# A change to a kernel

A Trainium2 kernel in Tile. Each change is traced through the code before it is run; then its result is given, and at the end why.

## The inputs

From the reference program:

~~~python
D_MODEL = 2048
BATCH = 1
SEQ = 256
DEPTH = 1
GRID_W = 64
CTX_LEN = 256
HEAD_DIM = 128
F_GROUPS = 4
F_W = F_GROUPS * HEAD_DIM
NA_HEADS = 8
NA_W = NA_HEADS * HEAD_DIM
NA_KH = 8
NA_KW = 16
C_GROUPS = 4
C_W = C_GROUPS * HEAD_DIM
CHUNK = 128
D_FF = 5632
CONV_W = 3
EPS = 1e-6
NEG_INF = -1e30
OFF_F = 0
OFF_Q = OFF_F + F_W
OFF_K = OFF_Q + NA_W
OFF_V = OFF_K + NA_W
OFF_C = OFF_V + NA_W
OFF_GATE = OFF_C + 2 * C_W
IN_W = OFF_GATE + 3 * D_MODEL
kernel_name = "hybrid_fourier_natten_gmlp_dit_block"
_first_inputs = setup_inputs
_narrow_inputs = setup_inputs
~~~

The reference program's inputs, by name, type and shape:

~~~text
x: float32 [1, 256, 2048]
c: float32 [1, 2048]
ctx: float32 [1, 256, 2048]
c_ctx: float32 [2048]
ada_w: float32 [1, 2048, 12288]
ada_b: float32 [1, 12288]
norm1_w: float32 [1, 2048]
norm2_w: float32 [1, 2048]
w_in: float32 [1, 2048, 10752]
na_rpb: float32 [1, 8, 15, 31]
gmlp_norm_w: float32 [1, 512]
gmlp_ws: float32 [1, 4, 128, 128]
gmlp_bs: float32 [1, 4, 128]
w_f_out: float32 [1, 512, 2048]
w_na_out: float32 [1, 1024, 2048]
w_c_out: float32 [1, 512, 2048]
w_o: float32 [1, 2048, 2048]
ffn_up: float32 [1, 2048, 11264]
ffn_conv_w: float32 [1, 3, 5632]
ffn_conv_b: float32 [1, 5632]
ffn_down: float32 [1, 5632, 2048]
final_norm_w: float32 [2048]
~~~

## The kernel

This version passes the check below.

~~~python
from contextlib import ExitStack
import concourse.bass as bass
import concourse.tile as tile
from concourse import mybir
from concourse._compat import with_exitstack
from concourse.masks import make_identity
F32 = mybir.dt.float32
F32R = mybir.dt.float32r
AF = mybir.ActivationFunctionType
ALU = mybir.AluOpType
AX = mybir.AxisListType
PSUM = bass.MemoryType.PSUM
P = 128
D = 2048
KT = D // P
T = 256
NT = T // P
NH = 8
FF = 5632
FT = FF // P
CH = [12, 12, 10, 10]
RAWN = 3072
NRAW = 336
NB = D // 512
EPS = 1e-6
KH = 6
RAW_BUFS = 3
WK_BUFS = 3
T2K = 9
HID_BUFS = 15
AHEAD = 3
SCALE = float(P) ** -0.5
@with_exitstack
def block_kernel(ctx: ExitStack, tc: tile.TileContext, a: dict):
    nc = tc.nc
    act, dve, pe = nc.scalar, nc.vector, nc.tensor
    const = ctx.enter_context(tc.tile_pool(name="const", bufs=1))
    rawp = ctx.enter_context(tc.tile_pool(name="rawp", bufs=RAW_BUFS))
    spl = ctx.enter_context(tc.tile_pool(name="spl", bufs=3))
    tmp = ctx.enter_context(tc.tile_pool(name="tmp", bufs=T2K))
    small = ctx.enter_context(tc.tile_pool(name="small", bufs=4))
    ps = ctx.enter_context(tc.tile_pool(name="ps", bufs=8, space=PSUM))
    def psum():
        return ps.tile([P, 512], F32, name="ps_t", tag="ps")
    def t2k():
        return tmp.tile([P, 512], F32, name="t2k", tag="t2k")
    def t1k():
        return tmp.tile([P, T], F32, name="t1k", tag="t1k", bufs=4)
    stream = a["stream"]
    cur = {"raw": None, "n": 0, "off": RAWN}
    def chunk(n, *key):
        if cur["off"] + n > RAWN:
            cur["raw"] = rawp.tile([P, RAWN], F32, name="raw", tag="raw")
            nc.sync.dma_start(cur["raw"], a["w"][cur["n"]])
            cur["n"] += 1
            cur["off"] = 0
        o = cur["off"]
        cur["off"] += n
        stream.append((cur["n"] - 1, o, n) + key)
        return cur["raw"][:, o:o + n]
    def split(src, hi, lo):
        act.copy(hi, src)
        dve.tensor_tensor(lo, src, hi.bitcast(F32), op=ALU.subtract)
    def split_w(src, n):
        hi = spl.tile([P, 1024], F32R, name="whi", tag="whi")
        lo = spl.tile([P, 1024], F32R, name="wlo", tag="wlo")
        split(src, hi[:, :n], lo[:, :n])
        return hi, lo
    def mm3(out, l_hi, l_lo, r_hi, r_lo, start, stop):
        pe.matmul(out, l_hi, r_hi, start=start, stop=False)
        pe.matmul(out, l_hi, r_lo, start=False, stop=False)
        pe.matmul(out, l_lo, r_hi, start=False, stop=stop)
    ident = const.tile([P, P], F32, name="ident")
    make_identity(nc, ident)
    ones = const.tile([P, P], F32, name="ones")
    nc.gpsimd.memset(ones, 1.0)
    eps = const.tile([P, 1], F32, name="eps")
    nc.gpsimd.memset(eps, EPS)
    def load_const(name, shape):
        t = const.tile(shape, F32, name=name + "_sb")
        nc.gpsimd.dma_start(t, a[name])
        return t
    cc = load_const("cc", [P, KT, 2])
    sel = load_const("sel", [4, 2])
    adab = load_const("adab", [P, 4, KT, 2])
    nw = load_const("nw", [P, 2, KT, 2])
    convs = load_const("convs", [P, FT, 4])
    bst = load_const("bst", [P, 4])
    sc = const.tile([P, KT, 2], F32, name="sc")
    act.activation(sc, cc, AF.Silu)
    cst = const.tile([P, KT, 4], F32R, name="cst")
    act.copy(cst[:, :, 0:2], sc)
    dve.tensor_tensor(cst[:, :, 2:4], sc, cst[:, :, 0:2].bitcast(F32), op=ALU.subtract)
    rb_pool = ctx.enter_context(tc.tile_pool(name="rb", bufs=1, side="left"))
    rb_hi = rb_pool.tile([P, KT, T], F32R, name="rb_hi")
    rb_lo = rb_pool.tile([P, KT, T], F32R, name="rb_lo")
    ra_stack = ExitStack()
    ra_pool = ra_stack.enter_context(tc.tile_pool(name="ra", bufs=1, side="right"))
    ra_hi = ra_pool.tile([P, KT, T], F32R, name="ra_hi")
    ra_lo = ra_pool.tile([P, KT, T], F32R, name="ra_lo")
    x_stack = ExitStack()
    xp = x_stack.enter_context(tc.tile_pool(name="xp", bufs=1))
    xs = xp.tile([P, KT, 512], F32, name="xs")
    for i in range(4):
        nc.sync.dma_start(xs[:, 4 * i:4 * i + 4, :], a["xct"][:, 4 * i:4 * i + 4, :])
    ssq = psum()
    for k in range(KT):
        sq = t2k()
        act.activation(sq, xs[:, k, :], AF.Square)
        pe.matmul(ssq, ones, sq, start=(k == 0), stop=(k == KT - 1))
    rstd_x = xp.tile([P, 512], F32, name="rstd_x")
    act.activation(rstd_x, ssq, AF.Sqrt, bias=eps, scale=1.0 / D)
    dve.reciprocal(rstd_x, rstd_x)
    wkp = x_stack.enter_context(tc.tile_pool(name="wkp", bufs=WK_BUFS))
    kps = [psum() for _ in range(KH)]
    halves = ((ra_hi, ra_lo), (rb_hi, rb_lo))
    for g in range(8):
        pm = psum()
        for c in range(8):
            hi, lo = split_w(chunk(1024, "ada_e", g, c), 1024)
            for j in range(2):
                kk = c * 2 + j
                pe.matmul(pm[0:4], cst[:, kk, :], hi[:, j * 512:(j + 1) * 512], start=(kk == 0), stop=False)
                pe.matmul(pm[0:4], cst[:, kk, :], lo[:, j * 512:(j + 1) * 512], start=False, stop=(kk == KT - 1))
        rows = t2k()
        act.copy(rows[0:4], pm[0:4])
        pc = psum()
        for j in range(4):
            pe.matmul(pc[:, 2 * j:2 * j + 2], rows[0:4, j * P:(j + 1) * P], sel, start=True, stop=True)
        mod = small.tile([P, 8], F32, name="mod", tag="mod")
        ks = slice(2 * g, 2 * g + 2)
        dve.tensor_tensor(mod[:, 0:4], pc[:, 0:4], adab[:, 0, ks, :].rearrange("p k b -> p (k b)"), op=ALU.add)
        dve.tensor_tensor(mod[:, 4:8], pc[:, 4:8], adab[:, 1, ks, :].rearrange("p k b -> p (k b)"), op=ALU.add)
        dve.scalar_tensor_tensor(mod[:, 4:8], mod[:, 4:8], 1.0, nw[:, 0, ks, :].rearrange("p k b -> p (k b)"),
                                 op0=ALU.add, op1=ALU.mult)
        for j in range(2):
            k = 2 * g + j
            xn = t2k()
            dve.tensor_tensor(xn, xs[:, k, :], rstd_x, op=ALU.mult)
            h = t2k()
            for s, (r_hi, r_lo) in enumerate(halves):
                act.activation(h[:, s * T:(s + 1) * T], xn[:, s * T:(s + 1) * T], AF.Identity,
                               bias=mod[:, 2 * j + s:2 * j + s + 1], scale=mod[:, 4 + 2 * j + s:5 + 2 * j + s])
                split(h[:, s * T:(s + 1) * T], r_hi[:, k, :], r_lo[:, k, :])
            hi = wkp.tile([P, KH * P], F32R, name="wk_hi", tag="wk_hi")
            lo = wkp.tile([P, KH * P], F32R, name="wk_lo", tag="wk_lo")
            split(chunk(KH * P, "wk6", k), hi, lo)
            for h_ in range(KH):
                for s, (r_hi, r_lo) in enumerate(halves):
                    out = kps[h_][:, s * T:(s + 1) * T]
                    st = (k == 0 and s == 0)
                    en = (k == KT - 1 and s == 1)
                    w_hi = hi[:, h_ * P:(h_ + 1) * P]
                    w_lo = lo[:, h_ * P:(h_ + 1) * P]
                    pe.matmul(out, w_hi, r_hi[:, k, :], start=st, stop=False, skip_group_check=True)
                    pe.matmul(out, w_hi, r_lo[:, k, :], start=False, stop=False, skip_group_check=True)
                    pe.matmul(out, w_lo, r_hi[:, k, :], start=False, stop=en, skip_group_check=True)
    x_stack.close()
    att_stack = ExitStack()
    attp = att_stack.enter_context(tc.tile_pool(name="attp", bufs=1, side="left"))
    kT = attp.tile([P, NH, 512], F32, name="kT")
    v = attp.tile([P, 4, NH * P], F32, name="v")
    for h_ in range(KH):
        act.copy(kT[:, h_, :], kps[h_])
    dft_n = attp.tile([P, NT, 512], F32, name="dft_n")
    nc.gpsimd.dma_start(dft_n, a["dft_n"])
    dft_h = attp.tile([P, 2, P], F32, name="dft_h")
    nc.gpsimd.dma_start(dft_h, a["dft_h"])
    gnw = attp.tile([P, 512], F32, name="gnw")
    nc.gpsimd.dma_start(gnw, a["gnw"])
    wst = attp.tile([P, 4, P], F32, name="wst")
    nc.gpsimd.dma_start(wst, a["wst"])
    streams = ((ra_hi, ra_lo), (rb_hi, rb_lo))
    bg = {"jobs": [], "every": 2, "count": 0}
    def weights(n, *key):
        hi, lo = split_w(chunk(n, *key), n)
        bg["count"] += 1
        if bg["jobs"] and bg["count"] % bg["every"] == 0:
            try:
                next(bg["jobs"][0])
            except StopIteration:
                bg["jobs"].pop(0)
        return hi, lo
    def finish_bg():
        for job in bg["jobs"]:
            for _ in job:
                pass
        bg["jobs"] = []
    def proj_b(key, ncol, strs, evac):
        nt = ncol // P
        outs = [[psum() for _ in strs] for _ in range(nt)]
        step = 1024 // ncol
        for c in range(KT // step):
            hi, lo = weights(1024, *key, c)
            for kk in range(step):
                k = c * step + kk
                for j in range(nt):
                    o = kk * ncol + j * P
                    for s, (r_hi, r_lo) in enumerate(strs):
                        mm3(outs[j][s][:, 0:T], hi[:, o:o + P], lo[:, o:o + P], r_hi[:, k, :], r_lo[:, k, :],
                            k == 0, k == KT - 1)
        for j in range(nt):
            for s in range(len(strs)):
                evac(j, s, outs[j][s])
    def proj_a(key, nk, lhs, ntt, evac):
        outs = [psum() for _ in range(ntt)]
        for c in range(nk // 2):
            hi, lo = weights(1024, *key, c)
            for kk in range(2):
                k = 2 * c + kk
                for t in range(ntt):
                    l_hi, l_lo = lhs(k, t)
                    mm3(outs[t], l_hi, l_lo, hi[:, kk * 512:(kk + 1) * 512], lo[:, kk * 512:(kk + 1) * 512],
                        k == 0, k == nk - 1)
        for t in range(ntt):
            evac(t, outs[t])
    def lhs_of(hi, lo):
        return lambda k, t: (hi[:, k, t * P:(t + 1) * P], lo[:, k, t * P:(t + 1) * P])
    lhs_h = lhs_of(ra_hi, ra_lo)
    lhs_hc = lhs_of(rb_hi, rb_lo)
    def lhs_all(k, t):
        return lhs_h(k, t) if t < NT else lhs_hc(k, t - NT)
    def ev_k(j, s, o):
        act.copy(kT[:, KH + j, s * T:(s + 1) * T], o[:, 0:T])
    def ada_sum(blk):
        acc = tmp.tile([P, 512], F32, name="acc", tag="acc", bufs=2)
        for c in range(8):
            w = chunk(1024, "ada_l", blk, c)
            for kk in range(2):
                k = c * 2 + kk
                if k == 0:
                    dve.tensor_scalar(acc, w[:, 0:512], sc[:, 0, 0:1], None, op0=ALU.mult)
                else:
                    dve.scalar_tensor_tensor(acc, w[:, kk * 512:(kk + 1) * 512], sc[:, k, 0:1], acc,
                                             op0=ALU.mult, op1=ALU.add)
            if c < 7:
                yield None
        yield acc
    def ada_row(dst, blk, brow):
        for acc in ada_sum(blk):
            if acc is None:
                yield
        br = t2k()[0:1]
        nc.gpsimd.dma_start(br, a["adab_rows"][brow])
        o = psum()
        pe.matmul(o, ones, acc, start=True, stop=False)
        pe.matmul(o, ones[0:1, :], br, start=False, stop=True)
        act.copy(dst(), o)
        yield
    mod2 = const.tile([P, 2, KT], F32, name="mod2")
    def ada_col(which, blk, b):
        for acc in ada_sum(blk):
            if acc is None:
                yield
        o = psum()
        for j in range(4):
            pe.matmul(o[:, j:j + 1], acc[:, j * P:(j + 1) * P], ones[:, 0:1], start=True, stop=True)
        dst = mod2[:, which, 4 * b:4 * b + 4]
        dve.tensor_tensor(dst, o[:, 0:4], adab[:, 2 + which, 4 * b:4 * b + 4, 0], op=ALU.add)
        if which == 1:
            dve.scalar_tensor_tensor(dst, dst, 1.0, nw[:, 1, 4 * b:4 * b + 4, 0], op0=ALU.add, op1=ALU.mult)
        yield
    gt = {}
    for b in range(NB):
        bg["jobs"].append(ada_col(0, 4 + b, b))
    for b in range(NB):
        bg["jobs"].append(ada_col(1, 8 + b, b))
    for b in range(NB):
        bg["jobs"].append(ada_row(lambda b=b: gt["g1"][:, b * 512:(b + 1) * 512], b, b))
    proj_b(("wk2",), 2 * P, streams, ev_k)
    for nb in range(2):
        def ev_v(t, o, nb=nb):
            act.copy(v[:, t, nb * 512:(nb + 1) * 512], o)
        proj_a(("wv", nb), KT, lhs_all, 4, ev_v)
    qT = None
    for h_ in range(NH):
        if h_ % 2 == 0:
            qT = attp.tile([P, 2, T], F32, name="qT", tag="qT", bufs=2)
            def ev_q(j, s, o, qT=qT):
                act.activation(qT[:, j, :], o[:, 0:T], AF.Copy, scale=SCALE)
            proj_b(("wq", h_ // 2), 2 * P, streams[0:1], ev_q)
        pT = [t2k() for _ in range(NT)]
        for t in range(NT):
            bias = t1k()
            nc.gpsimd.dma_start(bias, a["bias"][h_, t])
            s_ = psum()
            pe.matmul(s_, qT[:, h_ % 2, t * P:(t + 1) * P], kT[:, h_, :], start=True, stop=True)
            dve.tensor_tensor(s_[:, 0:T], s_[:, 0:T], bias, op=ALU.add)
            nmax = small.tile([P, 1], F32, name="nmax", tag="nmax")
            dve.reduce_max(nmax, s_, axis=AX.X, negate=True)
            e = t2k()
            den = small.tile([P, 1], F32, name="den", tag="den")
            act.activation(e, s_, AF.Exp, bias=nmax, scale=1.0, accum_out=den)
            dve.reciprocal(den, den)
            dve.tensor_scalar(e, e, den, None, op0=ALU.mult)
            tp = psum()
            for j in range(4):
                pe.transpose(tp[:, j * P:(j + 1) * P], e[:, j * P:(j + 1) * P], ident)
            dve.tensor_copy(pT[t], tp)
        o = psum()
        for t in range(NT):
            for j in range(4):
                pe.matmul(o[:, t * P:(t + 1) * P], v[:, j, h_ * P:(h_ + 1) * P], pT[t][:, j * P:(j + 1) * P],
                          start=(j == 0), stop=(j == 3))
        split(o[:, 0:T], rb_hi[:, 4 + h_, :], rb_lo[:, 4 + h_, :])
    f_sb = [None, None]
    def ev_f(t, o):
        f_sb[t] = t2k()
        act.copy(f_sb[t], o)
    proj_a(("wf",), KT, lhs_h, NT, ev_f)
    for g in range(4):
        o = psum()
        for t in range(NT):
            pe.matmul(o, f_sb[t][:, g * P:(g + 1) * P], dft_n[:, t, :], start=(t == 0), stop=(t == NT - 1))
        ab = t2k()
        act.copy(ab, o)
        y = psum()
        pe.matmul(y[:, 0:T], dft_h[:, 0, :], ab[:, 0:T], start=True, stop=False)
        pe.matmul(y[:, 0:T], dft_h[:, 1, :], ab[:, T:2 * T], start=False, stop=True)
        split(y[:, 0:T], rb_hi[:, g, :], rb_lo[:, g, :])
    u = [None, None]
    vz = [None, None]
    def ev_u(t, o):
        u[t] = t2k()
        act.activation(u[t], o, AF.Gelu)
    def ev_vz(t, o):
        vz[t] = t2k()
        act.activation(vz[t], o, AF.Gelu)
    proj_a(("wz", 1), KT, lhs_h, NT, ev_vz)
    proj_a(("wz", 0), KT, lhs_h, NT, ev_u)
    for t in range(NT):
        st = small.tile([P, 4, 6], F32, name="st", tag="st")
        ag = small.tile([P, 4, 2], F32, name="ag", tag="ag")
        sd = small.tile([P, 4], F32, name="sd", tag="sd")
        for g in range(4):
            dve.bn_stats(st[:, g, :], vz[t][:, g * P:(g + 1) * P])
            dve.bn_aggr(ag[:, g, :], st[:, g, :])
        act.activation(sd, ag[:, :, 1], AF.Sqrt, bias=eps, scale=1.0)
        dve.reciprocal(sd, sd)
        for g in range(4):
            dve.tensor_scalar(vz[t][:, g * P:(g + 1) * P], vz[t][:, g * P:(g + 1) * P], ag[:, g, 0:1], sd[:, g:g + 1],
                              op0=ALU.subtract, op1=ALU.mult)
        dve.tensor_tensor(vz[t], vz[t], gnw, op=ALU.mult)
        sp = psum()
        for g in range(4):
            pe.matmul(sp[:, g * P:(g + 1) * P], wst[:, g, :], vz[t][:, g * P:(g + 1) * P], start=True, stop=True)
        for g in range(4):
            dve.scalar_tensor_tensor(u[t][:, g * P:(g + 1) * P], sp[:, g * P:(g + 1) * P], bst[:, g:g + 1],
                                     u[t][:, g * P:(g + 1) * P], op0=ALU.add, op1=ALU.mult)
        tp = psum()
        for g in range(4):
            pe.transpose(tp[:, g * P:(g + 1) * P], u[t][:, g * P:(g + 1) * P], ident)
        split(tp.rearrange("p (g t) -> p g t", g=4), rb_hi[:, 12:16, t * P:(t + 1) * P], rb_lo[:, 12:16, t * P:(t + 1) * P])
    att_stack.close()
    g1_stack = ExitStack()
    g1p = g1_stack.enter_context(tc.tile_pool(name="g1p", bufs=1, side="left"))
    g1 = gt["g1"] = g1p.tile([P, D], F32, name="g1")
    m_stack = ExitStack()
    mp = m_stack.enter_context(tc.tile_pool(name="mp", bufs=1, side="left"))
    m_hi = mp.tile([P, KT, T], F32R, name="m_hi")
    m_lo = mp.tile([P, KT, T], F32R, name="m_lo")
    lhs_b = lhs_of(rb_hi, rb_lo)
    for nb in range(NB):
        gate = {}
        for br in range(3):
            def ev_g(t, o, br=br):
                gate[br, t] = t2k()
                act.activation(gate[br, t], o, AF.Sigmoid)
            proj_a(("wg", nb, br), KT, lhs_h, NT, ev_g)
            base, n = ((0, 4), (4, 8), (12, 4))[br]
            def ev_b(t, o, br=br):
                dve.tensor_tensor(gate[br, t], gate[br, t], o, op=ALU.mult)
                if br > 0:
                    dve.tensor_tensor(gate[0, t], gate[0, t], gate[br, t], op=ALU.add)
            proj_a(("wbr", nb, br), n, lambda k, t, base=base: lhs_b(base + k, t), NT, ev_b)
        for t in range(NT):
            tp = psum()
            for j in range(4):
                pe.transpose(tp[:, j * P:(j + 1) * P], gate[0, t][:, j * P:(j + 1) * P], ident)
            split(tp.rearrange("p (g t) -> p g t", g=4), m_hi[:, 4 * nb:4 * nb + 4, t * P:(t + 1) * P],
                  m_lo[:, 4 * nb:4 * nb + 4, t * P:(t + 1) * P])
    ra_stack.close()
    fp = ctx.enter_context(tc.tile_pool(name="fp", bufs=1, side="right"))
    x2 = fp.tile([P, NT, D], F32, name="x2")
    nc.sync.dma_start(x2, a["x_tok"])
    ss2 = fp.tile([P, NT, NB], F32, name="ss2")
    lhs_m = lhs_of(m_hi, m_lo)
    for nb in range(NB):
        def ev_o(t, o, nb=nb):
            cs = slice(nb * 512, (nb + 1) * 512)
            w = t2k()
            dve.tensor_tensor(w, o, g1[:, cs], op=ALU.mult)
            dve.tensor_tensor(x2[:, t, cs], x2[:, t, cs], w, op=ALU.add)
            act.activation(w, x2[:, t, cs], AF.Square, accum_out=ss2[:, t, nb:nb + 1])
        proj_a(("wo", nb), KT, lhs_m, NT, ev_o)
    finish_bg()
    m_stack.close()
    g1_stack.close()
    def rstd_of(parts):
        r = small.tile([P, 1], F32, name="rstd", tag="rstd")
        dve.reduce_sum(r, parts, axis=AX.X)
        act.activation(r, r, AF.Sqrt, bias=eps, scale=1.0 / D)
        dve.reciprocal(r, r)
        return r
    rs = [rstd_of(ss2[:, t, :]) for t in range(NT)]
    for b in range(NB):
        xn = [t2k() for _ in range(NT)]
        for t in range(NT):
            dve.tensor_scalar(xn[t], x2[:, t, b * 512:(b + 1) * 512], rs[t], None, op0=ALU.mult)
        for jj in range(2):
            tp = psum()
            for j in range(2):
                for t in range(NT):
                    pe.transpose(tp[:, j * T + t * P:j * T + (t + 1) * P],
                                 xn[t][:, (2 * jj + j) * P:(2 * jj + j + 1) * P], ident)
            for j in range(2):
                k = 4 * b + 2 * jj + j
                h2 = t1k()
                dve.tensor_scalar(h2, tp[:, j * T:(j + 1) * T], mod2[:, 1, k:k + 1], mod2[:, 0, k:k + 1],
                                  op0=ALU.mult, op1=ALU.add)
                split(h2, rb_hi[:, k, :], rb_lo[:, k, :])
    g2 = fp.tile([P, D], F32, name="g2")
    hidp = ctx.enter_context(tc.tile_pool(name="hidp", bufs=HID_BUFS, side="left"))
    for b in range(NB):
        bg["jobs"].append(ada_row(lambda b=b: g2[:, b * 512:(b + 1) * 512], 12 + b, 4 + b))
    hids = [[] for _ in CH]
    def up(c, i0, i1):
        hid = hids[c]
        for i in range(i0, i1):
            ft = sum(CH[:c]) + i
            outs = [psum(), psum()]
            for q in range(4):
                hi, lo = weights(1024, "wup", ft, q)
                for kk in range(4):
                    k = 4 * q + kk
                    for j in range(2):
                        o = kk * 256 + j * P
                        mm3(outs[j][:, 0:T], hi[:, o:o + P], lo[:, o:o + P], rb_hi[:, k, :], rb_lo[:, k, :],
                            k == 0, k == KT - 1)
            pa, pg = outs
            y = t1k()
            act.activation(y, pa[:, 0:T], AF.Identity, bias=convs[:, ft, 3:4], scale=convs[:, ft, 1:2])
            dve.scalar_tensor_tensor(y[:, 1:T], pa[:, 0:T - 1], convs[:, ft, 0:1], y[:, 1:T], op0=ALU.mult, op1=ALU.add)
            dve.scalar_tensor_tensor(y[:, 0:T - 1], pa[:, 1:T], convs[:, ft, 2:3], y[:, 0:T - 1], op0=ALU.mult, op1=ALU.add)
            act.activation(y, y, AF.Silu)
            dve.tensor_tensor(y, y, pg[:, 0:T], op=ALU.mult)
            h_hi = hidp.tile([P, T], F32R, name="hid_hi", tag="hid_hi")
            h_lo = hidp.tile([P, T], F32R, name="hid_lo", tag="hid_lo")
            split(y, h_hi, h_lo)
            hid.append((h_hi, h_lo))
    fin = fp.tile([P, NT, NB], F32, name="fin")
    def down(c, hid):
        n = CH[c]
        last = c == len(CH) - 1
        def lhs(k, t):
            return hid[k][0][:, t * P:(t + 1) * P], hid[k][1][:, t * P:(t + 1) * P]
        for nb in range(NB):
            def ev_d(t, o, nb=nb):
                cs = slice(nb * 512, (nb + 1) * 512)
                w = t2k()
                dve.tensor_tensor(w, o, g2[:, cs], op=ALU.mult)
                dve.tensor_tensor(x2[:, t, cs], x2[:, t, cs], w, op=ALU.add)
                if last:
                    act.activation(w, x2[:, t, cs], AF.Square, accum_out=fin[:, t, nb:nb + 1])
            proj_a(("wdn", sum(CH[:c]), nb), n, lhs, NT, ev_d)
    bg["every"] = 2
    up(0, 0, CH[0])
    finish_bg()
    for c in range(len(CH)):
        if c + 1 < len(CH):
            up(c + 1, 0, AHEAD)
        down(c, hids[c])
        if c + 1 < len(CH):
            up(c + 1, AHEAD, CH[c + 1])
    fnw = rawp.tile([P, RAWN], F32, name="raw", tag="raw")
    nc.sync.dma_start(fnw[:, 0:D], a["fnw"])
    assert cur["n"] <= NRAW, cur["n"]
    rf = [rstd_of(fin[:, t, :]) for t in range(NT)]
    for t in range(NT):
        for nb in range(NB):
            cs = slice(nb * 512, (nb + 1) * 512)
            o = t2k()
            dve.scalar_tensor_tensor(o, x2[:, t, cs], rf[t], fnw[:, cs], op0=ALU.mult, op1=ALU.mult)
            nc.sync.dma_start(a["out"][t * P:(t + 1) * P, cs], o)
def _host_layout(inp):
    import numpy as np
    f32 = np.float32
    A = {}
    g = {k: np.asarray(v) for k, v in inp.items()}
    def chan(w, n=KT):
        return w.reshape(n, P).T
    def kblk(w):
        K = w.shape[0] // P
        return w.reshape(K, P, -1).transpose(1, 0, 2).reshape(P, -1)
    x, ctx = g["x"][0], g["ctx"][0]
    xt = x.T.reshape(KT, P, T).transpose(1, 0, 2)
    ct = ctx.T.reshape(KT, P, T).transpose(1, 0, 2)
    A["xct"] = np.concatenate([xt, ct], axis=2)
    A["x_tok"] = x.reshape(NT, P, D).transpose(1, 0, 2)
    A["cc"] = np.stack([chan(g["c"][0]), chan(g["c_ctx"])], axis=2)
    A["sel"] = np.array([[1, 0], [0, 1], [1, 0], [0, 1]], f32)
    ab = g["ada_b"][0].reshape(6, D)
    A["adab"] = np.stack([np.stack([chan(ab[i])] * 2, axis=2) for i in (0, 1, 3, 4)], axis=1)
    A["adab_rows"] = np.concatenate([ab[2].reshape(NB, 1, 512), ab[5].reshape(NB, 1, 512)], axis=0)
    A["nw"] = np.stack([np.stack([chan(w)] * 2, axis=2) for w in (g["norm1_w"][0], g["norm2_w"][0])], axis=1)
    cw, cb = g["ffn_conv_w"][0], g["ffn_conv_b"][0]
    A["convs"] = np.stack([chan(cw[0], FT), chan(cw[1], FT), chan(cw[2], FT), chan(cb, FT)], axis=2)
    A["bst"] = g["gmlp_bs"][0].T
    A["wst"] = g["gmlp_ws"][0].transpose(2, 0, 1)
    A["gnw"] = np.broadcast_to(g["gmlp_norm_w"][0], (P, 512))
    A["fnw"] = np.broadcast_to(g["final_norm_w"], (P, D))
    n = np.arange(T)
    an = 2 * np.pi * ((n[:, None] * n[None, :]) % T) / T
    dn = np.concatenate([np.cos(an), np.sin(an)], axis=1) * float(T) ** -0.5
    A["dft_n"] = dn.astype(f32).reshape(NT, P, 512).transpose(1, 0, 2)
    n = np.arange(P)
    ah = 2 * np.pi * ((n[:, None] * n[None, :]) % P) / P
    A["dft_h"] = np.stack([np.cos(ah), -np.sin(ah)], axis=1) * float(P) ** -0.5
    rpb = g["na_rpb"][0]
    col = np.arange(64)
    cs = np.clip(col - 8, 0, 48)
    inside = (col[None, :] >= cs[:, None]) & (col[None, :] < cs[:, None] + 16)
    dc = np.clip(col[None, :] - col[:, None] + 15, 0, 30)
    r = np.arange(4)
    dr = r[None, :] - r[:, None] + 7
    b = rpb[:, dr[:, None, :, None], dc[None, :, None, :]]
    b = np.where(inside[None, None, :, None, :], b, f32(-1e30))
    A["bias"] = b.reshape(NH, NT, P, T)
    return {k: np.ascontiguousarray(v, dtype=f32) for k, v in A.items()}
def _host_stream(inp, stream):
    import numpy as np
    g = {k: np.asarray(v) for k, v in inp.items()}
    ada, w_in, up, down, wo = (g[k][0] for k in ("ada_w", "w_in", "ffn_up", "ffn_down", "w_o"))
    branch = [g[k][0] for k in ("w_f_out", "w_na_out", "w_c_out")]
    def take(w, k0, nk, c0, nc_):
        return w[k0 * P:(k0 + nk) * P, c0:c0 + nc_].reshape(nk, P, nc_).transpose(1, 0, 2)
    def two(w, k0, nk, c0, c1, nc_):
        return np.stack([take(w, k0, nk, c0, nc_), take(w, k0, nk, c1, nc_)], axis=2)
    def piece(name, *i):
        if name == "ada_e":
            return two(ada, 2 * i[1], 2, 256 * i[0], D + 256 * i[0], 256)
        if name == "ada_l":
            return take(ada, 2 * i[1], 2, 2 * D + 512 * i[0], 512)
        if name == "wk6":
            return take(w_in, i[0], 1, 1536, KH * P)
        if name == "wk2":
            return take(w_in, 4 * i[0], 4, 1536 + KH * P, 256)
        if name == "wq":
            return take(w_in, 4 * i[1], 4, 512 + 256 * i[0], 256)
        if name == "wv":
            return take(w_in, 2 * i[1], 2, 2560 + 512 * i[0], 512)
        if name == "wf":
            return take(w_in, 2 * i[0], 2, 0, 512)
        if name == "wz":
            return take(w_in, 2 * i[1], 2, 3584 + 512 * i[0], 512)
        if name == "wg":
            return take(w_in, 2 * i[2], 2, 4608 + D * i[1] + 512 * i[0], 512)
        if name == "wbr":
            return take(branch[i[1]], 2 * i[2], 2, 512 * i[0], 512)
        if name == "wo":
            return take(wo, 2 * i[1], 2, 512 * i[0], 512)
        if name == "wup":
            return two(up, 4 * i[1], 4, P * i[0], FF + P * i[0], P)
        if name == "wdn":
            return take(down, i[0] + 2 * i[2], 2, 512 * i[1], 512)
        raise KeyError(name)
    w = np.zeros((NRAW, P, RAWN), np.float32)
    for raw, off, n, *key in stream:
        w[raw, :, off:off + n] = piece(*key).reshape(P, n)
    return w
def kernel(**inputs):
    import concourse.bacc as _bacc
    from concourse.bass_utils import run_bass_kernel_spmd as _run
    arrays = _host_layout(inputs)
    nc = _bacc.Bacc("TRN2", target_bir_lowering=False, num_devices=1)
    aps, feed = {}, {}
    for name, arr in arrays.items():
        feed[f"in_{name}"] = arr
        aps[name] = nc.dram_tensor(f"in_{name}", arr.shape, F32, kind="ExternalInput").ap()
    aps["out"] = nc.dram_tensor("out_dram", (T, D), F32, kind="ExternalOutput").ap()
    aps["w"] = nc.dram_tensor("in_w", (NRAW, P, RAWN), F32, kind="ExternalInput").ap()
    aps["stream"] = []
    with tile.TileContext(nc) as tc:
        block_kernel(tc, aps)
    feed["in_w"] = _host_stream(inputs, aps["stream"])
    r = _run(nc, [feed], core_ids=[0])
    return r.results[0]["out_dram"].reshape(1, T, D)
~~~

## The check

Each version is built for the chip and then run in the instruction-level simulator with its race detector on. The run must end, and the outputs must be finite and agree with the reference within bounds. A version can fail by a data race, a semaphore race, a deadlock, NaN or inf, wrong values, a read of memory that it has not written, or a refusal by the build. The simulator fills memory that was never written with NaN and refuses most reads of bytes that still belong to an earlier tile. Tile gives a tile its slot at its first write; tiles of one tag take their slots in the order in which the code first writes them, while other ready work may be reordered; a deadlock over slots is found when the kernel is built.

## Change 1, to the kernel above

~~~diff
--- before.py
+++ after.py
@@ -26,7 +26,12 @@
 KH = 6
 RAW_BUFS = 3
 WK_BUFS = 3
-T2K = 9
+T2K = 6
+T1K = 3
+A2K = 4
+ACC = 3
+MISC = 2
+ATT_STEP = 2
 HID_BUFS = 15
 AHEAD = 3
 SCALE = float(P) ** -0.5
@@ -39,13 +44,19 @@
     spl = ctx.enter_context(tc.tile_pool(name="spl", bufs=3))
     tmp = ctx.enter_context(tc.tile_pool(name="tmp", bufs=T2K))
     small = ctx.enter_context(tc.tile_pool(name="small", bufs=4))
-    ps = ctx.enter_context(tc.tile_pool(name="ps", bufs=8, space=PSUM))
-    def psum():
-        return ps.tile([P, 512], F32, name="ps_t", tag="ps")
+    pp = {}
+    def psum_phase(name, **bufs):
+        if pp:
+            pp["stack"].close()
+        pp["stack"] = ExitStack()
+        pp["pool"] = pp["stack"].enter_context(tc.tile_pool(name="ps_" + name, bufs=1, space=PSUM))
+        pp["bufs"] = bufs
+    def psum(tag="acc"):
+        return pp["pool"].tile([P, 512], F32, name="ps_" + tag, tag=tag, bufs=pp["bufs"][tag])
     def t2k():
         return tmp.tile([P, 512], F32, name="t2k", tag="t2k")
-    def t1k():
-        return tmp.tile([P, T], F32, name="t1k", tag="t1k", bufs=4)
+    def t1k(tag="t1k", bufs=T1K):
+        return tmp.tile([P, T], F32, name=tag, tag=tag, bufs=bufs)
     stream = a["stream"]
     cur = {"raw": None, "n": 0, "off": RAWN}
     def chunk(n, *key):
@@ -103,7 +114,8 @@
     xs = xp.tile([P, KT, 512], F32, name="xs")
     for i in range(4):
         nc.sync.dma_start(xs[:, 4 * i:4 * i + 4, :], a["xct"][:, 4 * i:4 * i + 4, :])
-    ssq = psum()
+    psum_phase("in", acc=KH, misc=8 - KH)
+    ssq = psum("misc")
     for k in range(KT):
         sq = t2k()
         act.activation(sq, xs[:, k, :], AF.Square)
@@ -115,7 +127,7 @@
     kps = [psum() for _ in range(KH)]
     halves = ((ra_hi, ra_lo), (rb_hi, rb_lo))
     for g in range(8):
-        pm = psum()
+        pm = psum("misc")
         for c in range(8):
             hi, lo = split_w(chunk(1024, "ada_e", g, c), 1024)
             for j in range(2):
@@ -124,7 +136,7 @@
                 pe.matmul(pm[0:4], cst[:, kk, :], lo[:, j * 512:(j + 1) * 512], start=False, stop=(kk == KT - 1))
         rows = t2k()
         act.copy(rows[0:4], pm[0:4])
-        pc = psum()
+        pc = psum("misc")
         for j in range(4):
             pe.matmul(pc[:, 2 * j:2 * j + 2], rows[0:4, j * P:(j + 1) * P], sel, start=True, stop=True)
         mod = small.tile([P, 8], F32, name="mod", tag="mod")
@@ -162,6 +174,7 @@
     v = attp.tile([P, 4, NH * P], F32, name="v")
     for h_ in range(KH):
         act.copy(kT[:, h_, :], kps[h_])
+    psum_phase("mix", acc=ACC, misc=MISC, att=8 - ACC - MISC)
     dft_n = attp.tile([P, NT, 512], F32, name="dft_n")
     nc.gpsimd.dma_start(dft_n, a["dft_n"])
     dft_h = attp.tile([P, 2, P], F32, name="dft_h")
@@ -171,10 +184,16 @@
     wst = attp.tile([P, 4, P], F32, name="wst")
     nc.gpsimd.dma_start(wst, a["wst"])
     streams = ((ra_hi, ra_lo), (rb_hi, rb_lo))
-    bg = {"jobs": [], "every": 2, "count": 0}
+    bg = {"jobs": [], "jobs2": [], "every": 2, "count": 0}
     def weights(n, *key):
         hi, lo = split_w(chunk(n, *key), n)
         bg["count"] += 1
+        for _ in range(ATT_STEP):
+            if bg["jobs2"]:
+                try:
+                    next(bg["jobs2"][0])
+                except StopIteration:
+                    bg["jobs2"].pop(0)
         if bg["jobs"] and bg["count"] % bg["every"] == 0:
             try:
                 next(bg["jobs"][0])
@@ -242,7 +261,7 @@
                 yield
         br = t2k()[0:1]
         nc.gpsimd.dma_start(br, a["adab_rows"][brow])
-        o = psum()
+        o = psum("misc")
         pe.matmul(o, ones, acc, start=True, stop=False)
         pe.matmul(o, ones[0:1, :], br, start=False, stop=True)
         act.copy(dst(), o)
@@ -252,7 +271,7 @@
         for acc in ada_sum(blk):
             if acc is None:
                 yield
-        o = psum()
+        o = psum("misc")
         for j in range(4):
             pe.matmul(o[:, j:j + 1], acc[:, j * P:(j + 1) * P], ones[:, 0:1], start=True, stop=True)
         dst = mod2[:, which, 4 * b:4 * b + 4]
@@ -272,49 +291,59 @@
         def ev_v(t, o, nb=nb):
             act.copy(v[:, t, nb * 512:(nb + 1) * 512], o)
         proj_a(("wv", nb), KT, lhs_all, 4, ev_v)
-    qT = None
-    for h_ in range(NH):
-        if h_ % 2 == 0:
-            qT = attp.tile([P, 2, T], F32, name="qT", tag="qT", bufs=2)
-            def ev_q(j, s, o, qT=qT):
-                act.activation(qT[:, j, :], o[:, 0:T], AF.Copy, scale=SCALE)
-            proj_b(("wq", h_ // 2), 2 * P, streams[0:1], ev_q)
-        pT = [t2k() for _ in range(NT)]
+    qT = attp.tile([P, NH, T], F32, name="qT")
+    for b in range(4):
+        def ev_q(j, s, o, b=b):
+            act.activation(qT[:, 2 * b + j, :], o[:, 0:T], AF.Copy, scale=SCALE)
+        proj_b(("wq", b), 2 * P, streams[0:1], ev_q)
+    def a2k():
+        return attp.tile([P, 512], F32, name="a2k", tag="a2k", bufs=A2K)
+    def head(h_):
+        pT = []
         for t in range(NT):
-            bias = t1k()
+            bias = attp.tile([P, T], F32, name="bias", tag="bias", bufs=2)
             nc.gpsimd.dma_start(bias, a["bias"][h_, t])
-            s_ = psum()
-            pe.matmul(s_, qT[:, h_ % 2, t * P:(t + 1) * P], kT[:, h_, :], start=True, stop=True)
+            s_ = psum("att")
+            pe.matmul(s_, qT[:, h_, t * P:(t + 1) * P], kT[:, h_, :], start=True, stop=True)
             dve.tensor_tensor(s_[:, 0:T], s_[:, 0:T], bias, op=ALU.add)
             nmax = small.tile([P, 1], F32, name="nmax", tag="nmax")
             dve.reduce_max(nmax, s_, axis=AX.X, negate=True)
-            e = t2k()
+            e = a2k()
             den = small.tile([P, 1], F32, name="den", tag="den")
             act.activation(e, s_, AF.Exp, bias=nmax, scale=1.0, accum_out=den)
             dve.reciprocal(den, den)
             dve.tensor_scalar(e, e, den, None, op0=ALU.mult)
-            tp = psum()
+            yield
+            tp = psum("att")
             for j in range(4):
                 pe.transpose(tp[:, j * P:(j + 1) * P], e[:, j * P:(j + 1) * P], ident)
+            pT.append(a2k())
             dve.tensor_copy(pT[t], tp)
-        o = psum()
+            yield
+        o = psum("att")
         for t in range(NT):
             for j in range(4):
                 pe.matmul(o[:, t * P:(t + 1) * P], v[:, j, h_ * P:(h_ + 1) * P], pT[t][:, j * P:(j + 1) * P],
                           start=(j == 0), stop=(j == 3))
         split(o[:, 0:T], rb_hi[:, 4 + h_, :], rb_lo[:, 4 + h_, :])
+    def heads():
+        for h_ in range(NH):
+            for _ in head(h_):
+                yield
+            yield
+    bg["jobs2"] = [heads()]
     f_sb = [None, None]
     def ev_f(t, o):
         f_sb[t] = t2k()
         act.copy(f_sb[t], o)
     proj_a(("wf",), KT, lhs_h, NT, ev_f)
     for g in range(4):
-        o = psum()
+        o = psum("misc")
         for t in range(NT):
             pe.matmul(o, f_sb[t][:, g * P:(g + 1) * P], dft_n[:, t, :], start=(t == 0), stop=(t == NT - 1))
         ab = t2k()
         act.copy(ab, o)
-        y = psum()
+        y = psum("misc")
         pe.matmul(y[:, 0:T], dft_h[:, 0, :], ab[:, 0:T], start=True, stop=False)
         pe.matmul(y[:, 0:T], dft_h[:, 1, :], ab[:, T:2 * T], start=False, stop=True)
         split(y[:, 0:T], rb_hi[:, g, :], rb_lo[:, g, :])
@@ -341,16 +370,20 @@
             dve.tensor_scalar(vz[t][:, g * P:(g + 1) * P], vz[t][:, g * P:(g + 1) * P], ag[:, g, 0:1], sd[:, g:g + 1],
                               op0=ALU.subtract, op1=ALU.mult)
         dve.tensor_tensor(vz[t], vz[t], gnw, op=ALU.mult)
-        sp = psum()
+        sp = psum("misc")
         for g in range(4):
             pe.matmul(sp[:, g * P:(g + 1) * P], wst[:, g, :], vz[t][:, g * P:(g + 1) * P], start=True, stop=True)
         for g in range(4):
             dve.scalar_tensor_tensor(u[t][:, g * P:(g + 1) * P], sp[:, g * P:(g + 1) * P], bst[:, g:g + 1],
                                      u[t][:, g * P:(g + 1) * P], op0=ALU.add, op1=ALU.mult)
-        tp = psum()
+        tp = psum("misc")
         for g in range(4):
             pe.transpose(tp[:, g * P:(g + 1) * P], u[t][:, g * P:(g + 1) * P], ident)
         split(tp.rearrange("p (g t) -> p g t", g=4), rb_hi[:, 12:16, t * P:(t + 1) * P], rb_lo[:, 12:16, t * P:(t + 1) * P])
+    for job in bg["jobs2"]:
+        for _ in job:
+            pass
+    bg["jobs2"] = []
     att_stack.close()
     g1_stack = ExitStack()
     g1p = g1_stack.enter_context(tc.tile_pool(name="g1p", bufs=1, side="left"))
@@ -374,7 +407,7 @@
                     dve.tensor_tensor(gate[0, t], gate[0, t], gate[br, t], op=ALU.add)
             proj_a(("wbr", nb, br), n, lambda k, t, base=base: lhs_b(base + k, t), NT, ev_b)
         for t in range(NT):
-            tp = psum()
+            tp = psum("misc")
             for j in range(4):
                 pe.transpose(tp[:, j * P:(j + 1) * P], gate[0, t][:, j * P:(j + 1) * P], ident)
             split(tp.rearrange("p (g t) -> p g t", g=4), m_hi[:, 4 * nb:4 * nb + 4, t * P:(t + 1) * P],
@@ -408,7 +441,7 @@
         for t in range(NT):
             dve.tensor_scalar(xn[t], x2[:, t, b * 512:(b + 1) * 512], rs[t], None, op0=ALU.mult)
         for jj in range(2):
-            tp = psum()
+            tp = psum("misc")
             for j in range(2):
                 for t in range(NT):
                     pe.transpose(tp[:, j * T + t * P:j * T + (t + 1) * P],
@@ -419,6 +452,7 @@
                 dve.tensor_scalar(h2, tp[:, j * T:(j + 1) * T], mod2[:, 1, k:k + 1], mod2[:, 0, k:k + 1],
                                   op0=ALU.mult, op1=ALU.add)
                 split(h2, rb_hi[:, k, :], rb_lo[:, k, :])
+    psum_phase("ffn", acc=7, misc=1)
     g2 = fp.tile([P, D], F32, name="g2")
     hidp = ctx.enter_context(tc.tile_pool(name="hidp", bufs=HID_BUFS, side="left"))
     for b in range(NB):
@@ -472,6 +506,7 @@
         down(c, hids[c])
         if c + 1 < len(CH):
             up(c + 1, AHEAD, CH[c + 1])
+    pp["stack"].close()
     fnw = rawp.tile([P, RAWN], F32, name="raw", tag="raw")
     nc.sync.dma_start(fnw[:, 0:D], a["fnw"])
     assert cur["n"] <= NRAW, cur["n"]
~~~

### Trace

**Step 1. The diff, hunk by hunk.**
- Constants: `T2K` 9 to 6; new `T1K=3`, `A2K=4`, `ACC=3`, `MISC=2`, `ATT_STEP=2`.
- Pools: the single 8-slot PSUM tag `ps` becomes phased pools with tags `acc`, `misc` and `att`; `t1k` takes a tag and a buffer count.
- Input phase: `acc=6`, `misc=2`; `ssq`, `pm` and `pc` use `misc`, `kps` uses `acc`.
- After the `kT` copies: phase "mix" with `acc=3`, `misc=2`, `att=3`.
- `bg` gains `jobs2`; `weights` advances it twice per call.
- `ada_row` and `ada_col` take `misc`.
- `qT` becomes one [P, 8, 256] tile; attention becomes generators with tags `a2k` (4), `bias` (2) and `att` (3).
- The Fourier and gMLP stages, the gate transposes and the norm-2 transposes use `misc`.
- `jobs2` is drained before `att_stack.close()`.
- Phase "ffn" has `acc=7`, `misc=1`; the last PSUM stack closes before `fnw`.

**Step 2. PSUM size per phase.** A [P, 512] F32 tile is 2048 bytes, one bank. The phases take 6+2=8, 3+2+3=8 and 7+1=8 banks. `psum_phase` closes the previous stack before it opens the next pool, so each phase fits in the 8 banks.

**Step 3. Input phase.** Could six long-lived accumulators starve the rest? `kps = [psum() for _ in range(KH)]` is six `acc` tiles in six slots. For g=0, `ssq` is evacuated by the `Sqrt` activation, `pm` by `act.copy(rows[0:4], pm[0:4])`, and `pc` by the two `mod` additions. Each release depends on nothing that needs a third `misc` slot. Trips g=3 and g=7 repeat the pm, pc pair. `kps` is read by `act.copy(kT[:, h_, :], kps[h_])`, which stands before `psum_phase("mix", ...)`. This phase is sound.

**Step 4. SBUF space at the widest point, bytes per partition.**
- const, rounded to 32: 512+512+32+128+32+512+256+704+32+128+256+128 = 3232.
- `small`: (32+32+32+96+32+32+32)·4 = 1152.
- `rawp`: 3·12288 = 36864. `spl`: 6·4096 = 24576.
- `tmp`: 6·2048 + 3·1024 + 2·2048 = 19456.
- `rb` and `ra`: 65536.
- `attp`: kT 16384, v 16384, dft_n 4096, dft_h 1024, gnw 2048, wst 2048, qT 8·256·4 = 8192, a2k 8192, bias 2048, together 60416.

The total is 211232. The Trainium skill's SBUF page gives 224 KiB active less 16 KiB of descriptor scratch, about 208 KiB or 212992. The margin is about 1,600 bytes, so the sum fits. The input phase holds 150816 + 34816 + 18432 = 204064, also below. Any private scratch of `make_identity` is not printed.

**Step 5. First user of the mix phase's `acc`.** The call is `proj_b(("wk2",), 2 * P, streams, ev_k)`. Here `ncol` = 256, so `nt` = 2, and `strs` has two entries. `outs = [[psum() for _ in strs] for _ in range(nt)]` names four `acc` tiles, each in its own accumulation over k = 0..15. The tag has three slots. Does some reordering let the fourth take its turn?

First writes at c=0, kk=0, k=0:
- outs[0][0] takes acc slot 0.
- outs[0][1] takes slot 1.
- outs[1][0] takes slot 2.
- outs[1][1] finds no free slot. One must be released by an `evac` read of an earlier tile.

The evacuation of outs[0][0] is `act.copy(kT[:, KH + j, s * T:(s + 1) * T], o[:, 0:T])`, and it depends on the matmul with `stop` at k = 15.

**Step 6. Can the other three accumulators run ahead to k = 15?** Ready work may overtake the blocked matmul, so the blocked head alone is not proof. `step = 1024 // 256` = 4, giving four chunks c = 0..3, each with `hi, lo = weights(1024, *key, c)`. Tags `whi` and `wlo` have `bufs=3`.
- c=0 takes whi slot A; its readers include outs[1][1] at k = 0..3.
- c=1 takes slot B, with readers at k = 4..7.
- c=2 takes slot C, with readers at k = 8..11.
- c=3 needs a fourth slot for k = 12..15.

Every one of A, B and C still has a pending reader in outs[1][1], which has no bank. None can be released. Chunk 3 cannot be written, hence k = 12..15 cannot run for any accumulator, hence no `stop` matmul and no `evac`.

The cycle is closed: outs[1][1] waits for an `acc` slot, the slot waits for the k=15 matmul, that waits for the fourth `whi`, and the fourth `whi` waits for outs[1][1]. Engine order does not alter it, even with full reordering of PE, ACT and DVE work. Slots left by the input phase do not help either: that was another pool, and `acc` here owns exactly three.

**Step 7. Second instance.** `proj_a(("wv", nb), KT, lhs_all, 4, ev_v)` makes `outs = [psum() for _ in range(ntt)]` with `ntt` = 4 over eight weight chunks. It needs four `acc` slots against three in the same way; the fourth `whi` is wanted at c=3 while the first evacuation needs c=7. The same cycle arises. The later users (`wq`, `wf`, `wz`, `wg`, `wbr`, `wo`) need two accumulators each and fit.

**Step 8. Attention as a background job.** Each head makes 5 steps (two per t, then the final one), 40 in all. `wf` and the two `wz` calls make 24 `weights` calls, 48 advances, so the heads finish within them, and the drain loop covers any remainder before `att_stack.close()`. `a2k` in one head is e0, pT0, e1, pT1: four slots, where e0 is released after its transposes. `att` holds `s_`, `tp` or `o`, each read shortly after its writes. All `qT` heads are written before `bg["jobs2"] = [heads()]`. The writes to rb channels 4+h_ follow the `wv` reads in program order, and Tile tracks that dependency. They come before `wbr` reads them.

**Step 9. `T2K` = 6 and the FFN phase.** In the gate loop two gate[0] tiles stay live while two of a later branch come and go, plus at most one `br`: five of six. In FFN, `up` and `proj_a` take two `acc` each out of seven, and the single `misc` is evacuated within one job step. `acc` of `tmp` is unchanged at two buffers. Nothing blocks there.

**Step 10. Weighing.** Space fits, operands keep legal engines and memories, and the attention generators look sound. The certain fault, independent of the schedule, is four concurrent accumulators on a three-slot `acc` tag at `wk2`, locked against three weight slots; `wv` repeats it. It concerns slots, so the build should report it before any value is simulated. The forecast is a deadlock found when the kernel is built.

Verdict before the run: it deadlocks (chance of passing: 3 in 100).

### Result

The version deadlocked.

~~~text
DeadlockException: Deadlock detected!
Tile whi_1817 (needed by I-1819, InstTensorCopy from kernel.py::73) is waiting for a slot of tag 'whi' (without tag= or offset=, a tile's tag is its name) of pool 'spl' (bufs=3); all of that tag's slots are held by whi_1654, whi_1708, whi_1763.
Tile raw_2027 (needed by I-2028, InstDMACopy from kernel.py::65) is waiting for a slot of tag 'raw' (without tag= or offset=, a tile's tag is its name) of pool 'rawp' (bufs=3); all of that tag's slots are held by raw_1815, raw_1907, raw_1967.
Tile ps_acc_1653 (needed by I-1667, InstMatmult from kernel.py::81) is waiting for a slot of tag 'acc' of pool 'ps_mix' (bufs=3); all of that tag's slots are held by ps_acc_1650, ps_acc_1651, ps_acc_1652.
Tile bias_2969 (needed by I-2970, InstDMACopy from kernel.py::305) is waiting for a slot of tag 'bias' (without tag= or offset=, a tile's tag is its name) of pool 'attp' (bufs=2); all of that tag's slots are held by bias_2883, bias_2918.
If the tiles on a line above must be live at the same time, raise bufs= for their tag or give some of them another tag.
  line 618, in kernel: with tile.TileContext(nc) as tc:
~~~

## Trying a fix

Steps 5 and 6 found this fault: ps_acc_1653 waits while ps_acc_1650 to ps_acc_1652 hold the three slots, and whi_1817 waits on three held weights. Step 7 gives the same need at `wv`. The repair tried here supplies four `acc` slots within eight banks.

~~~diff
--- before.py
+++ after.py
@@ -30,5 +30,5 @@
 T1K = 3
 A2K = 4
-ACC = 3
+ACC = 4
 MISC = 2
 ATT_STEP = 2
~~~

Four `acc` slots let every accumulator of `wk2` and `wv` start, so each weight tile is read and released. The mix phase becomes 4+2+2 = 8 banks. The new risk is `att` falling to two slots, but `s_`, `tp` and `o` are each read out before the head needs a third live one. SBUF is untouched. A second fault that the deadlock hid, in the attention generators or a later phase, remains possible but looks unlikely. Chance of passing: 90 in 100.

The patched version passed the check.

The patched version passed: four `acc` slots carry `wk2` and `wv`, and two `att` slots serve the heads. The patch cures the fault and adds no order beyond what the slots impose. It gives up one `att` bank, and with it room for attention tiles to overlap. Taking the bank from `MISC` instead would have kept three, but no run tested that, and the patched version was not run on a chip.

## Why change 1 failed

The rule, from the check's statement on slots, is that a tile gets its slot at its first write, so accumulators that are open together need as many slots as there are accumulators when none can be read out before all have advanced. In the original kernel the same `proj_b` and `proj_a` calls were protected by `bufs=8` on the single tag `ps`.

On a chip. The build stops while the instructions are being ordered, so no program exists and nothing reaches a chip.

The trace in hindsight. The forecast of a deadlock was right. Steps 5 and 6 decided it, and they hold. The SBUF sum recounts to 211232 bytes, and the 40 attention steps against 48 advances also recount. Step 4 left the scratch of `make_identity` open. The patched version has the same SBUF tiles and builds, which settles that doubt. Step 7 named a second instance at `wv`, with `ntt` = 4. The message does not report it separately, and the patched version does not have it, since four slots hold four tiles.

To carry over. When one shared PSUM tag is split into several smaller ones, count for every caller the accumulators open at once (here `nt` times the streams, or `ntt`) against the new `bufs`. Then check whether the weight slots run out before the first evacuation.
